# Down-projection weight-unit order, timing of the side-buffer loads, and moving the residual-square statistic from GpSimd to ScalarE and VectorE

A Trainium2 kernel in raw Bass, reviewed for correctness before it was run.

## The reference

~~~python
import math
import jax, jax.numpy as jnp
from jax import lax
import numpy as np
D_MODEL = 1024
BATCH = 1
SEQ = 512
DEPTH = 2
CHUNK = 64
N_MIXERS = 4
Q_BLOCK = 128
EPS = 1e-6
NEG_INF = -1e30
CONV_WIDTH = 3
MLA_HEADS = 16
MLA_Q_LORA = 256
MLA_KV_LORA = 256
MLA_NOPE = 64
MLA_ROPE = 32
MLA_V = 64
ROPE_THETA = 10000.0
GMLP_BLOCK = 128
GMLP_HALF = 2 * D_MODEL
GMLP_GROUPS = 8
GMLP_GC = GMLP_HALF // GMLP_GROUPS
SWA_WINDOW = 128
WIN_CHUNKS = SWA_WINDOW // CHUNK
WIN_KEYS = WIN_CHUNKS * CHUNK
SWA_Q_HEADS = 16
SWA_KV_HEADS = 4
SWA_GROUP = SWA_Q_HEADS // SWA_KV_HEADS
SWA_HD = 64
REL_BUCKETS = 32
REL_MAX_DIST = 128
FFN_HIDDEN = ((8 * D_MODEL + 3 * 256 - 1) // (3 * 256)) * 256
kernel_name = "hybrid_chunk_causal_interleaved_trunk"
def n_layers_of(m):
    return len(range(m, DEPTH, N_MIXERS))
def rms_norm(x, g):
    xf = x.astype(jnp.float32)
    y = xf * lax.rsqrt(jnp.mean(xf * xf, axis=-1, keepdims=True) + EPS)
    return (y * g.astype(jnp.float32)).astype(x.dtype)
def layer_norm(x, g, b):
    xf = x.astype(jnp.float32)
    mu = jnp.mean(xf, axis=-1, keepdims=True)
    xc = xf - mu
    y = xc * lax.rsqrt(jnp.mean(xc * xc, axis=-1, keepdims=True) + EPS)
    return (y * g.astype(jnp.float32) + b.astype(jnp.float32)).astype(x.dtype)
def rope_tables(seq, dim):
    inv = ROPE_THETA ** (-jnp.arange(0, dim, 2, dtype=jnp.float32) / dim)
    ang = jnp.arange(seq, dtype=jnp.float32)[:, None] * inv[None, :]
    return jnp.cos(ang), jnp.sin(ang)
def apply_rope(x, cos, sin):
    x1, x2 = jnp.split(x.astype(jnp.float32), 2, axis=-1)
    return jnp.concatenate([x1 * cos - x2 * sin, x2 * cos + x1 * sin], axis=-1).astype(x.dtype)
def t5_bucket(rel):
    half = REL_BUCKETS // 2
    max_exact = half // 2
    ret = jnp.where(rel > 0, half, 0)
    n = jnp.abs(rel)
    nf = jnp.maximum(n, 1).astype(jnp.float32)
    large = max_exact + (jnp.log(nf / max_exact) / math.log(REL_MAX_DIST / max_exact)
                         * (half - max_exact)).astype(jnp.int32)
    large = jnp.minimum(large, half - 1)
    return ret + jnp.where(n < max_exact, n, large)
def short_conv_mixer(h, w_in, conv_w, w_out):
    b_gate, c_gate, xt = jnp.split(h @ w_in, 3, axis=-1)
    z = c_gate * xt
    conv = lax.conv_general_dilated(
        z, conv_w[:, None, :], window_strides=(1,), padding=[(CONV_WIDTH - 1, 0)],
        dimension_numbers=('NWC', 'WIO', 'NWC'), feature_group_count=D_MODEL)
    return (b_gate * conv) @ w_out
def mla_mixer(h, w_dq, q_g, w_uq, w_dkv, kv_g, w_ukv, w_o):
    bsz, s, _ = h.shape
    cq = rms_norm(h @ w_dq, q_g)
    q = (cq @ w_uq).reshape(bsz, s, MLA_HEADS, MLA_NOPE + MLA_ROPE)
    q_nope, q_rope = q[..., :MLA_NOPE], q[..., MLA_NOPE:]
    ckv = h @ w_dkv
    c_kv = rms_norm(ckv[..., :MLA_KV_LORA], kv_g)
    kv = (c_kv @ w_ukv).reshape(bsz, s, MLA_HEADS, MLA_NOPE + MLA_V)
    k_nope, v = kv[..., :MLA_NOPE], kv[..., MLA_NOPE:]
    cos, sin = rope_tables(s, MLA_ROPE)
    q_rope = apply_rope(q_rope, cos[:, None, :], sin[:, None, :])
    k_rope = apply_rope(ckv[..., MLA_KV_LORA:], cos, sin)
    scale = (MLA_NOPE + MLA_ROPE) ** -0.5
    pos = jnp.arange(s)
    outs = []
    for j in range(s // Q_BLOCK):
        q0, q1 = j * Q_BLOCK, (j + 1) * Q_BLOCK
        kend = q1
        logits = (jnp.einsum('bqhd,bkhd->bhqk', q_nope[:, q0:q1], k_nope[:, :kend])
                  + jnp.einsum('bqhr,bkr->bhqk', q_rope[:, q0:q1], k_rope[:, :kend]))
        logits = logits.astype(jnp.float32) * scale
        mask = (pos[None, :kend] // CHUNK) <= (pos[q0:q1, None] // CHUNK)
        logits = jnp.where(mask[None, None], logits, NEG_INF)
        p = jax.nn.softmax(logits, axis=-1).astype(v.dtype)
        outs.append(jnp.einsum('bhqk,bkhd->bqhd', p, v[:, :kend]))
    o = jnp.concatenate(outs, axis=1).reshape(bsz, s, MLA_HEADS * MLA_V)
    return o @ w_o
def gmlp_mixer(h, w_in, ln_g, ln_b, w_s, b_s, w_out):
    bsz, s, _ = h.shape
    uv = jax.nn.gelu(h @ w_in)
    u, v = uv[..., :GMLP_HALF], uv[..., GMLP_HALF:]
    v = layer_norm(v, ln_g, ln_b)
    v = v.reshape(bsz, s // GMLP_BLOCK, GMLP_BLOCK, GMLP_GROUPS, GMLP_GC)
    t = jnp.arange(GMLP_BLOCK)
    mask = (t[None, :] // CHUNK) <= (t[:, None] // CHUNK)
    ws = jnp.where(mask[None], w_s, jnp.zeros_like(w_s))
    z = jnp.einsum('gts,bnsgc->bntgc', ws, v) + b_s.T[None, None, :, :, None]
    return (u * z.reshape(bsz, s, GMLP_HALF)) @ w_out
def window_keys(t):
    nc = t.shape[1]
    tp = jnp.concatenate([jnp.zeros_like(t[:, :WIN_CHUNKS - 1]), t], axis=1)
    return jnp.concatenate([tp[:, w:w + nc] for w in range(WIN_CHUNKS)], axis=2)
def swa_sink_mixer(h, w_qkv, sinks, w_o, rel_bias):
    bsz, s, _ = h.shape
    nc = s // CHUNK
    qkv = h @ w_qkv
    qw, kvw = SWA_Q_HEADS * SWA_HD, SWA_KV_HEADS * SWA_HD
    q = qkv[..., :qw].reshape(bsz, nc, CHUNK, SWA_KV_HEADS, SWA_GROUP, SWA_HD)
    k = qkv[..., qw:qw + kvw].reshape(bsz, nc, CHUNK, SWA_KV_HEADS, SWA_HD)
    v = qkv[..., qw + kvw:].reshape(bsz, nc, CHUNK, SWA_KV_HEADS, SWA_HD)
    kw, vw = window_keys(k), window_keys(v)
    logits = jnp.einsum('bcqhgd,bckhd->bchgqk', q, kw).astype(jnp.float32) * SWA_HD ** -0.5
    qi = jnp.arange(CHUNK)
    kj = jnp.arange(WIN_KEYS)
    rel = kj[None, :] - (WIN_CHUNKS - 1) * CHUNK - qi[:, None]
    bias = rel_bias[t5_bucket(rel)].astype(jnp.float32)
    bias = bias.transpose(2, 0, 1).reshape(SWA_KV_HEADS, SWA_GROUP, CHUNK, WIN_KEYS)
    logits = logits + bias[None, None]
    key_chunk = jnp.arange(nc)[:, None] - (WIN_CHUNKS - 1) + kj[None, :] // CHUNK
    valid = key_chunk >= 0
    logits = jnp.where(valid[None, :, None, None, None, :], logits, NEG_INF)
    sink = jnp.broadcast_to(
        sinks.astype(jnp.float32).reshape(SWA_KV_HEADS, SWA_GROUP)[None, None, :, :, None, None],
        logits.shape[:-1] + (1,))
    p = jax.nn.softmax(jnp.concatenate([logits, sink], axis=-1), axis=-1)[..., :-1]
    o = jnp.einsum('bchgqk,bckhd->bcqhgd', p.astype(vw.dtype), vw)
    return o.reshape(bsz, s, qw) @ w_o
def swiglu_ffn(h, w_gate, w_up, w_down):
    return (jax.nn.silu(h @ w_gate) * (h @ w_up)) @ w_down
def setup_inputs(seed: int = 0) -> dict:
    key = jax.random.key(seed)
    ks = iter(jax.random.split(key, 40))
    f32 = jnp.float32
    def w(shape, fan_in):
        return jax.random.normal(next(ks), shape, f32) * fan_in ** -0.5
    def gain(shape):
        return 1.0 + 0.05 * jax.random.normal(next(ks), shape, f32)
    na, nb, ncm, nd = (n_layers_of(m) for m in range(N_MIXERS))
    d = D_MODEL
    return {
        "x": jax.random.normal(next(ks), (BATCH, SEQ, d), f32),
        "norm_mix_g": gain((DEPTH, d)),
        "norm_ffn_g": gain((DEPTH, d)),
        "ffn_w_gate": w((DEPTH, d, FFN_HIDDEN), d),
        "ffn_w_up": w((DEPTH, d, FFN_HIDDEN), d),
        "ffn_w_down": w((DEPTH, FFN_HIDDEN, d), FFN_HIDDEN),
        "final_norm_g": gain((d,)),
        "rel_bias": 0.5 * jax.random.normal(next(ks), (REL_BUCKETS, SWA_Q_HEADS), f32),
        "conv_w_in": w((na, d, 3 * d), d),
        "conv_w": w((na, CONV_WIDTH, d), CONV_WIDTH),
        "conv_w_out": w((na, d, d), d),
        "mla_w_dq": w((nb, d, MLA_Q_LORA), d),
        "mla_q_norm_g": gain((nb, MLA_Q_LORA)),
        "mla_w_uq": w((nb, MLA_Q_LORA, MLA_HEADS * (MLA_NOPE + MLA_ROPE)), MLA_Q_LORA),
        "mla_w_dkv": w((nb, d, MLA_KV_LORA + MLA_ROPE), d),
        "mla_kv_norm_g": gain((nb, MLA_KV_LORA)),
        "mla_w_ukv": w((nb, MLA_KV_LORA, MLA_HEADS * (MLA_NOPE + MLA_V)), MLA_KV_LORA),
        "mla_w_o": w((nb, MLA_HEADS * MLA_V, d), MLA_HEADS * MLA_V),
        "gmlp_w_in": w((ncm, d, 2 * GMLP_HALF), d),
        "gmlp_ln_g": gain((ncm, GMLP_HALF)),
        "gmlp_ln_b": 0.02 * jax.random.normal(next(ks), (ncm, GMLP_HALF), f32),
        "gmlp_w_s": w((ncm, GMLP_GROUPS, GMLP_BLOCK, GMLP_BLOCK), GMLP_BLOCK),
        "gmlp_b_s": gain((ncm, GMLP_GROUPS, GMLP_BLOCK)),
        "gmlp_w_out": w((ncm, GMLP_HALF, d), GMLP_HALF),
        "swa_w_qkv": w((nd, d, (SWA_Q_HEADS + 2 * SWA_KV_HEADS) * SWA_HD), d),
        "swa_sinks": jax.random.normal(next(ks), (nd, SWA_Q_HEADS), f32),
        "swa_w_o": w((nd, SWA_Q_HEADS * SWA_HD, d), SWA_Q_HEADS * SWA_HD),
    }
def reference(x, norm_mix_g, norm_ffn_g, ffn_w_gate, ffn_w_up, ffn_w_down, final_norm_g,
              rel_bias, conv_w_in, conv_w, conv_w_out, mla_w_dq, mla_q_norm_g, mla_w_uq,
              mla_w_dkv, mla_kv_norm_g, mla_w_ukv, mla_w_o, gmlp_w_in, gmlp_ln_g, gmlp_ln_b,
              gmlp_w_s, gmlp_b_s, gmlp_w_out, swa_w_qkv, swa_sinks, swa_w_o):
    for i in range(DEPTH):
        m, j = i % N_MIXERS, i // N_MIXERS
        h = rms_norm(x, norm_mix_g[i])
        if m == 0:
            y = short_conv_mixer(h, conv_w_in[j], conv_w[j], conv_w_out[j])
        elif m == 1:
            y = mla_mixer(h, mla_w_dq[j], mla_q_norm_g[j], mla_w_uq[j], mla_w_dkv[j],
                          mla_kv_norm_g[j], mla_w_ukv[j], mla_w_o[j])
        elif m == 2:
            y = gmlp_mixer(h, gmlp_w_in[j], gmlp_ln_g[j], gmlp_ln_b[j], gmlp_w_s[j],
                           gmlp_b_s[j], gmlp_w_out[j])
        else:
            y = swa_sink_mixer(h, swa_w_qkv[j], swa_sinks[j], swa_w_o[j], rel_bias)
        x = x + y
        h = rms_norm(x, norm_ffn_g[i])
        x = x + swiglu_ffn(h, ffn_w_gate[i], ffn_w_up[i], ffn_w_down[i])
    return rms_norm(x, final_norm_g)
_drawn_inputs = setup_inputs
def setup_inputs(seed=0):
    import zlib
    import numpy as np
    out = dict(_drawn_inputs(seed))
    spreads = {}
    factors = {'mla_q_norm_g': 8.0, 'mla_kv_norm_g': 8.0}
    for name, (base, spread) in spreads.items():
        noise = np.random.default_rng([zlib.crc32(name.encode()), seed]).standard_normal(out[name].shape)
        drawn = base * np.exp(spread * noise) if base else spread * noise
        out[name] = __import__('jax').numpy.asarray(drawn.astype(out[name].dtype))
    for name, factor in factors.items():
        out[name] = (out[name] * factor).astype(out[name].dtype)
    return out
~~~

## The kernel before

This version passed the check below.

Parts that the change does not touch are left out, as marked.

~~~python
from contextlib import ExitStack
import concourse.bass as bass
from concourse import mybir
F32 = mybir.dt.float32
F32R = mybir.dt.float32r
ACT = mybir.ActivationFunctionType
ALU = mybir.AluOpType
ds = bass.ds
P = 128
EPS = 1e-6
X_BANK, X_BANKS = 3, 4
STAT_BANK = 7
OPS = 7
X_OF = [0, 1, 2, 3, 5, 4, 6]
def make_plan():
    shape = {
        "conv_in": (3, 8, [0, 1, 2], 3, [0, 1, 2]),
        "conv_out": (4, 2, [0, 1, 2, 3], 4, [0, 1, 2, 3]),
        "latent": (5, 1, [0, 1, 2, 3, 0], 5, [0, 1, 2, 3, 4]),
        "kv_up": (4, 1, [2, 3, 0, 1], 0, []),
        "q_up": (4, 1, [2, 3, 0, 1], 0, []),
        "mla_out": (4, 2, [0, 1, 2, 3], 4, [0, 1, 2, 3]),
# ... lines 23 to 51 left out
def trunk_kernel(nc, w, consts, out):
    x_dram = w["x"].rearrange("b s d -> (b s) d")
    out_dram = out.rearrange("b s d -> (b s) d")
    S, D = x_dram.shape
    F = w["ffn_w_gate"].shape[2]
    DC = D // P
    FC = F // P
    TB = S // P
    HEADS, NOPE, ROPE, VD = 16, 64, 32, 64
    QK = NOPE + ROPE
    HALF = ROPE // 2
    LORA = w["mla_w_dq"].shape[2]
    LC = LORA // P
    SCALE = float(QK) ** -0.5
    PAIRS = HEADS // 2
    GROUP = 4
    GROUPS = HEADS // GROUP
# ... lines 69 to 77 left out
    G_ROWS = at
    L_OFF = [P * j * (j + 1) // 2 for j in range(TB)]
    L_COLS = L_OFF[-1] + TB * P
    PT_OFF = {0: 0, 1: 512, 3: 896, 2: 1024}
    with ExitStack() as ctx:
        cursor = [0]
        ARENA = 207 * 1024
        arena = ctx.enter_context(nc.sbuf_tensor("arena", [P, ARENA // 4], F32))
# ... lines 86 to 115 left out
        _, TMP, TMP_END = place("tmp_region", [P, 3848], F32)
# ... lines 117 to 121 left out
        N = S // 2
# ... lines 123 to 150 left out
        LAT = DC
        FREE_HI, FREE_LO = HID + (LAT + 2 * LC) * S * 4, HL + (LAT + 2 * LC) * S * 4
# ... lines 153 to 174 left out
        KP = FC // 2
        UNITS = [(0, 2), (2, 2), (4, 2), (6, 2), (8, 2), (10, 1)]
        GROUPS_K = [(0, 4), (4, 4), (8, 3)]
        GROUP_UNITS = (2, 4, 6)
        assert sum(n for _, n in UNITS) == KP == sum(n for _, n in GROUPS_K)
        x_in_hid, _, e = place("x_in_hid", [P, 2, 2, 4, N], F32R, HID)
        side, SIDE, e = place("side", [P, KP, S], F32, e)
        w_in_side, _, e2 = place("w_in_side", [P, 2, 5, S], F32R, SIDE)
        assert e2 <= e
        o_nat, _, e = place("o_nat", [P, TB, D], F32, XG)
        x_sum, _, e = place("x_sum", [P, KP, N], F32, e)
        gain_row, _, e = place("gain_row", [P, D], F32, e)
        assert e <= XG_END
        xm_hi, _, _ = place("xm_hi", [P, DC, S], F32R, HL)
        chain_rest, _, e = place("chain_rest", [P, 3, S], F32, TMP)
        sq_back = chain_rest
        x_front, _, e = place("x_front", [P, 2, 3, N], F32R, e)
        gained, _, e = place("gained", [P, S], F32, e)
        assert e <= TMP_END
        low, sums, rec = (small[:, 8 * n:8 * n + 8].rearrange("p (b j) -> p b j", b=2) for n in range(3))
        inv_col, minus_inv = small[:, 0:TB], small[:, 4:4 + TB]
        ss_right, ss_left, part_c = small[:, 8:8 + TB], small[:, 16:16 + TB], small[:, 24:24 + TB]
        root_c, inv_c = small[:, 32:32 + TB], small[:, 40:40 + TB]
        ps = ctx.enter_context(nc.psum_tensor("ps", [P, 8, 512], F32))
        def sem(name):
            return ctx.enter_context(nc.semaphore(name))
        ident_in, tables_in, mix_in, gain_in = sem("ident_in"), sem("tables_in"), sem("mix_in"), sem("gain_in")
        x_in = [sem(f"x_in{c}") for c in range(4)]
        raw_in = [sem(f"raw_in{s}") for s in range(4)]
# ... lines 204 to 254 left out
            if not isinstance(value, int):
                eng.sem_inc(passed[eng.engine], 1)
        def chunked(m):
            return m.rearrange("(c p) n -> p c n", p=P)
        conv_in, conv_out = chunked(w["conv_w_in"][0]), chunked(w["conv_w_out"][0])
        w_dq, w_uq = chunked(w["mla_w_dq"][0]), chunked(w["mla_w_uq"][0])
        w_dkv, w_ukv, w_o = chunked(w["mla_w_dkv"][0]), chunked(w["mla_w_ukv"][0]), chunked(w["mla_w_o"][0])
        gates = [chunked(w["ffn_w_gate"][l]) for l in range(2)]
        ups = [chunked(w["ffn_w_up"][l]) for l in range(2)]
        downs = [chunked(w["ffn_w_down"][l]) for l in range(2)]
        EVERY = (0, 1)
        def last_square(i):
            return gained[:, :] if i == DC - 1 else sq_back[:, i - 4, :]
        BACK, BACK_BANK = [4, 5, 6, 7, 0, 1, 2, 3], [2, 3, 4, 5, 6, 7, 2, 3]
        PRODUCTS = [
            ("A11", "chain", 0, True, (0, 1), 0, inv_col),
            ("sum", "chain", 4, True, (2, 3), 1, inv_col),
            ("sum", "chain", 0, False, (0, 1), 1, minus_inv),
            ("sum", "side", 4, False, (0, 1), 1, inv_col),
            ("sum", "side", 0, False, (2, 3), 1, minus_inv),
            ("A12", "own", 6, True, (0, 1), 0, inv_col),
            ("A22", "chain", 0, False, (2, 3), 0, inv_col),
        ]
        LAST_P = OPS - 1
        UNIT_ORDER = list(range(36)) + [36, 39, 37, 40, 38, 41]
        UNIT_NO = {n: i + 1 for i, n in enumerate(UNIT_ORDER)}
        def hid_block(name, g):
            k0, n = GROUPS_K[g]
            odd, half = {"A11": (0, 0), "A12": (1, 0), "A21": (0, 1), "A22": (1, 1)}[name]
            return hid[:, 2 * k0 + odd:2 * (k0 + n):2, half * N:(half + 1) * N]
        def sum_block(g):
            k0, n = GROUPS_K[g]
            return x_sum[:, k0:k0 + n, :]
        def x_source(pos, g):
            return sum_block(g) if PRODUCTS[pos][0] == "sum" else hid_block(PRODUCTS[pos][0], g)
        def x_slot(g):
            return x_front if g == 2 else x_in_hid[:, g]
# ... lines 292 to 294 left out
        W_NS, USED_NS, SUM_NS, X_NS = 42, 41, 12, 21
# ... lines 296 to 304 left out
        def w_slot(n, part):
# ... lines 306 to 309 left out
            return wgt[:, part, n % 4, 0:count * S].rearrange("p (k m) -> p k m", m=S)
        def down_w_hi(eng, l, n):
            pos, u = divmod(n, 6)
            buffer = PRODUCTS[pos][1]
# ... lines 314 to 320 left out
            if pos == LAST_P and u >= 3:
                eng.wait_ge(dw_lo, W_NS * l + UNIT_NO[29])
            elif n >= 4:
                eng.wait_ge(dw_used, USED_NS * l + n - 3)
            nc.scalar.activation(w_slot(n, 0), w_buffer(buffer, u), ACT.Copy).then_inc(dw_hi, 1)
        def down_w_lo(eng, l, n):
            pos, u = divmod(n, 6)
            eng.wait_ge(dw_hi, W_NS * l + UNIT_NO[n])
            nc.vector.tensor_tensor(w_slot(n, 1), w_buffer(PRODUCTS[pos][1], u), w_slot(n, 0).bitcast(F32),
                                    ALU.subtract).then_inc(dw_lo, 1)
        def down_x_sum(eng, l, pos, g):
            if PRODUCTS[pos][0] != "sum":
# ... lines 333 to 342 left out
            nc.vector.tensor_tensor(sum_block(g), a, b, op).then_inc(dx_sum, 1)
        def down_x_hi(eng, l, pos, g):
            if pos == 0:
                eng.wait_ge(h_new, PAIRS_F * l + sum(GROUPS_K[g]))
            elif PRODUCTS[pos][0] == "sum":
                eng.wait_ge(dx_sum, SUM_NS * l + 3 * (pos - 1) + g + 1)
            if pos:
                eng.wait_ge(dw_used, USED_NS * l + 6 * (pos - 1) + GROUP_UNITS[g])
            nc.scalar.activation(x_slot(g)[:, 0], x_source(pos, g), ACT.Copy).then_inc(dx_hi, 1)
        def down_x_lo(eng, l, pos, g):
            eng.wait_ge(dx_hi, X_NS * l + 3 * pos + g + 1)
            nc.vector.tensor_tensor(x_slot(g)[:, 1], x_source(pos, g), x_slot(g)[:, 0].bitcast(F32),
# ... lines 355 to 466 left out
            chunk_products(name, 0, 0, early, ready, ready0)
            at = 4 if norm == 2 else 2
            chunk_products(name, 0, 1, early[:at], ready, ready0)
            if norm is not None:
                statistic(norm)
            chunk_products(name, 0, 1, early[at:], ready, ready0)
            chunk_products(name, 0, 0, late, ready, ready0)
            chunk_products(name, 0, 1, late, ready, ready0)
        X_POOL = DC - 3
        def squares_before(n):
            return (0, X_POOL, X_POOL + DC, X_POOL + 2 * DC, X_POOL + 3 * DC)[n]
        ROOT = {0: 0, 1: 1, 2: 2, 3: 5, 4: 6}
        SQ_NEW = [X_POOL, X_POOL + DC + 2]
        def mean_rows(part):
            nc.tensor.matmul(ps[:, STAT_BANK, :], mean[:, :], part, start=True, stop=True).then_inc(stat_done, 1)
        def mean_of_parts(hi, lo):
            nc.tensor.matmul(ps[:, STAT_BANK, :], mean_r[:, :], hi[:, :], start=True, stop=False)
            nc.tensor.matmul(ps[:, STAT_BANK, :], mean_r[:, :], lo[:, :], start=False, stop=True).then_inc(stat_done, 1)
        def statistic(norm):
            pe = nc.tensor
            pe.wait_ge(sq_added, squares_before(norm + 1))
            pe.wait_ge(inv_ready, ROOT[norm])
            mean_rows(sq_sum[:, :])
        def norm_rows(eng, n):
            if n % 2:
# ... lines 492 to 498 left out
        Q_BANK = [6, 7, 3, 6, 7, 3, 6, 7, 6, 7, 6, 7]
# ... lines 500 to 503 left out
        PAIRS_F = FC // 2
# ... lines 505 to 527 left out
        PART_SIZE, PART_DONE, USED_BEFORE = [1, 3, 1, 2], [1, 4, 5, 7], [1, 4, 6, 7]
        READY = [1, 4, 4, 4, 7, 5, 7]
# ... lines 530 to 546 left out
        def _(sp):
            def load_x(c):
                n = D // 4
                sp.dma_start(x_nat[:, :, c * n:(c + 1) * n],
                             x_dram.rearrange("(t p) d -> p t d", p=P)[:, :, c * n:(c + 1) * n]).then_inc(x_in[c], 16)
            sp.dma_start(ident, consts[:, 0:P]).then_inc(ident_in, 16)
            load_x(0)
            load_unit(sp, "conv_in", 0, 0)
# ... lines 555 to 558 left out
            def load_group(l, i, par):
                if isinstance(i, int):
                    sp.wait_ge(w_lo, U0[("conv_out", "mla_out")[l]] + 6 + 2 * par)
                else:
                    wait_apart(sp, op_lo, op_no(l, i, par, 0) - OPS)
                m = (gates, ups)[par][l]
                sp.dma_start(pair_raw[:, par, :, :], m[:, :, ds(i * (2 * P), 2 * P)]).then_inc(pair_in[par], 16)
            def load_down(l):
                for u in range(6):
                    if u % 2 == 0:
                        sp.wait_ge(op_lo, op_no(l, PAIRS_F - 1, 1, 0) + (0, OPS, OPS)[u // 2])
                    sp.dma_start(w_buffer("chain", u), down_rows(l, u, 0, 0)).then_inc(chain_in[u // 2], 16)
                sp.wait_ge(op_used, 2 * OPS * PAIRS_F * (l + 1))
                for u in range(6):
                    sp.dma_start(w_buffer("side", u), down_rows(l, u, 1, 1)).then_inc(side_in[u // 2], 16)
                for u in range(6):
                    sp.wait_ge(dx_sum, SUM_NS * l + 9 + (1, 1, 2, 2, 3, 3)[u])
                    sp.dma_start(w_buffer("own", u), down_rows(l, u, 1, 0)).then_inc(own_in[u // 2], 16)
            def spread_rope(g):
                sp.wait_ge(q_rot, g + 1)
                for k in range(GROUP):
                    hd = GROUP * g + k
                    first = (NOPE, 0)[hd % 2]
                    for n in range(2):
                        sp.dma_start(q_Ts[hd % 2][first + n * ROPE:first + (n + 1) * ROPE, hd // 2, :],
                                     q_turned[k * ROPE:(k + 1) * ROPE, g % 2, n, :]).then_inc(q_rope_in[hd // 2], 16)
            for name in shape:
                ub, n = shape[name][0:2]
                if name == "q_up":
                    sp.wait_ge(w_used, U0["latent"] + 2 * LC + 1)
                    sp.wait_ge(k_rope_done, 1)
                    for par in range(2):
                        rows_to = slice(NOPE, P) if par == 0 else slice(0, 2 * ROPE)
                        sp.dma_start(k_T[rows_to, par::2, :],
                                     k_rope[NOPE:P, :].unsqueeze(1).broadcast_to([2 * ROPE, PAIRS, S])).then_inc(k_rope_in, 16)
                for u in range(2 if name == "conv_in" else 0, ub):
                    if name == "latent" and u < 4:
                        sp.wait_ge(dw_lo, UNIT_NO[36 + u])
                    load_unit(sp, name, 0, u)
                if name == "q_up":
# ... lines 599 to 612 left out
            for t in range(TB):
                sp.wait_ge(out_final[0], t + 1)
                if t >= 2:
                    sp.wait_ge(out_final[1], t - 1)
                sp.dma_start(out_dram[t * P:(t + 1) * P, :], o_nat[:, t, :]).then_inc(stored, 16)
            sp.wait_ge(stored, 16 * TB)
        def latents(pool):
            pool.wait_ge(tile_done, 2)
            pool.dma_start(mask[:, :], consts[:, P:P + S]).then_inc(tables_in, 16)
            for n, table in enumerate((k_own, k_other)):
                pool.dma_start(table[:, :], consts[:, P + (n + 3) * S:P + (n + 4) * S]).then_inc(tables_in, 16)
            for n, table in enumerate((q_cos, q_sin)):
                pool.dma_start(table[:, :], consts[:, P + (n + 1) * S:P + (n + 2) * S]).then_inc(q_tables_in, 16)
        @block.gpsimd
        def _(pool):
            nc.gpsimd.memset(mean[:, :], 1.0 / D).then_inc(mean_set, 1)
            nc.gpsimd.memset(small[:, :], EPS).then_inc(mean_set, 1)
            nc.gpsimd.memset(z[:, 0:2], 0.0).then_inc(z_pad, 1)
            def load_gains(row, g):
                n = g.shape[0]
                pool.dma_start(gain_rows[row:row + n, :], g).then_inc(gain_in, 16)
            load_gains(rows["ffn0"], w["norm_ffn_g"].rearrange("l (r c) -> (l r) c", c=P))
            load_gains(rows["final"], w["final_norm_g"].rearrange("(r c) -> r c", c=P))
# ... lines 636 to 638 left out
            def add_square(m):
                pool.wait_ge(x_copied, m + 1)
                wait(pool, sq_added, m)
                nc.gpsimd.tensor_tensor(sq[:, :], xT[:, m, :], xT[:, m, :], ALU.mult).then_inc(sq_new, 1)
                pool.wait_ge(sq_new, m + 1)
                pool.wait_ge(sq_zero, 1)
                nc.gpsimd.tensor_tensor(sq_sum[:, :], sq_sum[:, :], sq[:, :], ALU.add).then_inc(sq_added, 1)
            def weight_sums(l, i, par):
                b = blocks(par)
                done = i * 4 + (4 * PAIRS_F * l + 2 * par)
                free = op_no(l, i, par, 0) - OPS
                wait(pool, pair_in[par], i * 16 + 16 * (PAIRS_F * l + 1))
                if not isinstance(free, int) or free >= 0:
                    wait(pool, op_lo, free + 4)
                    wait(pool, sum_done, done)
                nc.gpsimd.tensor_tensor(wide(w_sum, 0), b["A21"], b["A22"], ALU.add).then_inc(sum_done, 1)
                if not isinstance(free, int) or free >= 0:
                    wait(pool, op_lo, free + 4)
                    wait(pool, sum_ve, done)
                wait(pool, sum_done, done + 1)
                nc.gpsimd.tensor_tensor(wide(w_sum, 1), wide(w_sum, 0), b["A11"], ALU.subtract).then_inc(sum_done, 1)
            def ffn(l):
                with pool.Fori(1, PAIRS_F) as i:
                    for par in range(2):
                        weight_sums(l, i, par)
            nc.gpsimd.memset(sq_sum[:, :], 0.0).then_inc(sq_zero, 1)
            for m in range(X_POOL):
                add_square(m)
            def normalise(hd):
                par = hd % 2
                for n, js in enumerate(((3, 1), (2, 0))):
                    pool.wait_ge(rec_done, 2 * hd + n + 1)
                    for j in js:
                        blk = prob[:, par, L_OFF[j]:L_OFF[j] + (j + 1) * P]
                        ins = nc.gpsimd.tensor_scalar(blk, blk, rec[:, par, j:j + 1], 1.0, ALU.mult, ALU.mult)
                ins.then_inc(p_ready, 1)
            def o_weights_lo(u):
                v, s, _, _ = unit_numbers("mla_out", 0, u)
                pool.wait_ge(w_hi, v + 1)
                if u == 0:
                    pool.wait_ge(w_lo, v)
                nc.gpsimd.tensor_tensor(wgt_lo[:, s, :], raw[:, s, :], wgt_hi[:, s, :].bitcast(F32),
                                        ALU.subtract).then_inc(w_lo, 1)
            def down_sums(l):
                for pos, buffer, odd, half in ((1, "chain", 0, 1), (2, "chain", 1, 1), (4, "side", 0, 1), (6, "chain", 1, 0)):
                    if pos == 6 and l:
                        pool.dma_start(gain_row[:, :], w["final_norm_g"].unsqueeze(0).broadcast_to([P, D])
                                       ).then_inc(gain_row_in, 16)
                    for u in range(6):
                        pool.wait_ge(dw_lo, W_NS * l + UNIT_NO[6 * (2 if pos == 6 else pos - 1) + u])
                        pool.dma_start(w_buffer(buffer, u), down_rows(l, u, odd, half), accum_op=ALU.add
                                       ).then_inc({"chain": chain_added, "side": side_added}[buffer][u // 2], 16)
            def back_squares():
                count, made = squares_before(2), X_POOL + DC - 1
                for i in range(4):
                    pool.wait_ge(x_back, i + 1)
                    to = sq if i else sq_sum
                    if i:
                        pool.wait_ge(sq_added, count + i)
                    nc.gpsimd.tensor_tensor(to[:, :], xT[:, BACK[i], :], xT[:, BACK[i], :],
                                            ALU.mult).then_inc(sq_new if i else sq_added, 1)
                    if i:
                        pool.wait_ge(sq_new, made + i)
                        nc.gpsimd.tensor_tensor(sq_sum[:, :], sq_sum[:, :], sq[:, :], ALU.add).then_inc(sq_added, 1)
            weight_sums(0, 0, 0)
            ffn(0)
            down_sums(0)
            back_squares()
            latents(pool)
            for hd in range(HEADS):
                normalise(hd)
                if hd % 2 and 3 <= hd // 2 < 7:
                    o_weights_lo(hd // 2 - 3)
            weight_sums(1, 0, 0)
            ffn(1)
            down_sums(1)
        @block.scalar
        def _(sc):
            sc.dma_start(gain_rows[0:2 * DC, :],
                         w["norm_mix_g"].rearrange("l (r c) -> (l r) c", c=P)).then_inc(mix_in, 16)
# ... lines 719 to 727 left out
            def x_copy(m):
                sc.wait_ge(x_lo, m + 1)
                nc.scalar.activation(xT[:, m, :], ps[:, X_BANK + m % X_BANKS, :], ACT.Copy).then_inc(x_copied, 1)
            def front_unit_hi(u):
                sc.wait_ge(raw_in[u], 16)
# ... lines 733 to 750 left out
            for m, to in zip(range(X_POOL, DC), (c_r, x_r, y)):
                nc.scalar.activation(to[:, :], xT[:, m, :], ACT.Square).then_inc(sq_other, 1)
            prepare(sc, unit_hi, "conv_in", 0, 0)
            nc.scalar.preload_act_table_set("natural_log_exp_and_others")
# ... lines 755 to 775 left out
            def out_body(name, i):
                l = int(name == "mla_out")
                for u in range(4):
# ... lines 779 to 786 left out
                    if m > 1:
                        wait(sc, sq_added, squares_before(2 * l + 1) + m)
                    nc.scalar.activation((sq if m else sq_sum)[:, :], xT[:, m, :],
                                         ACT.Square).then_inc(sq_new if m else sq_added, 1)
                    if m % 2 == 0:
                        x_op_hi_of(l, c, 0, 0, 2)
# ... lines 793 to 855 left out
                nc.scalar.activation(o_nat[:, :, m * P:(m + 1) * P], ps[:, 2 + m % 2, :].rearrange("p (t f) -> p t f", t=TB),
                                     ACT.Copy).then_inc(h_copied, 1)
            def square_half(t, half):
                wait(sc, squared, TB * (1 - half) + t)
                to = (ss_left, ss_right)[half]
                nc.scalar.activation(sq[:, :], o_nat[:, t, half * S:(half + 1) * S], ACT.Square,
                                     accum_out=to[:, t:t + 1]).then_inc(squared, 1)
            def down(l):
                if l:
                    copy_h(0)
                    copy_h(1)
                down_x_hi(sc, l, 0, 2)
                for n in range(4, 36):
                    pos, r = divmod(n, 6)
                    if l and n in (5, 6, 7):
                        copy_h(2 * n - 8)
                        copy_h(2 * n - 7)
                    down_w_hi(sc, l, n)
                    if r == 5:
                        down_x_hi(sc, l, pos + 1, 0)
                    if r in (1, 3) and pos:
                        down_x_hi(sc, l, pos, (r + 1) // 2)
                    if l and n in (32, 35):
                        ts = PRODUCTS[(3, 4)[n == 35]][4]
                        sc.wait_ge(added, 8 * l + (4, 5)[n == 35])
                        for t in ts:
                            square_half(t, 1)
                for n in UNIT_ORDER[36:]:
                    down_w_hi(sc, l, n)
                    if n in (37, 38):
                        down_x_hi(sc, l, LAST_P, n - 36)
            def back_hi(i):
                m = BACK[i]
                sc.wait_ge(x_back, i + 1)
                sc.wait_ge(dx_lo, X_NS)
                nc.scalar.activation(xm_hi[:, m, :], xT[:, m, :], ACT.Copy,
                                     scale=gain[:, rows["mix1"] + m:rows["mix1"] + m + 1]).then_inc(x_hi, 1)
            def back_square(i):
                nc.scalar.activation(last_square(i), xT[:, BACK[i], :], ACT.Square).then_inc(back_squared, 1)
            ffn(0, 1)
            down(0)
            for i in range(4):
                back_hi(i)
            for u in range(2):
                sc.wait_ge(dw_used, 36 + u + 1)
                unit_hi(sc, "latent", 0, u)
            for i in range(4, DC):
                back_hi(i)
            sc.wait_ge(dw_lo, W_NS)
            for i in range(4, DC):
                back_square(i)
            sc.wait_ge(tile_done, 2)
            unit_hi(sc, "latent", 0, 2)
            def square(k, c):
                sc.wait_ge(w_used, U0["latent"] + (LC + 1) * k + c + 1)
                if k:
                    sc.wait_ge(stat_done, 4)
                nc.scalar.activation(lat_square[:, c, :], ps[:, (LC + 1) * k + c, :], ACT.Square).then_inc(lat_sq, 1)
            def latent_rows(k):
                sc.wait_ge(ms_done, k + 1)
                nc.scalar.activation(inv_lat[:, :], lat_mean[:, :], ACT.Ln).then_inc(log_done, 1)
# ... lines 917 to 926 left out
            unit_hi(sc, "latent", 0, 3)
            sc.wait_ge(sq_added, squares_before(3))
            for c in range(LC):
                square(0, c)
# ... lines 931 to 1032 left out
        def _(ve):
# ... lines 1034 to 1053 left out
            for n, part in enumerate((x_r, y)):
                ve.wait_ge(sq_other, n + 2)
                if n:
                    ve.wait_ge(sq_rest, n)
                nc.vector.tensor_tensor(c_r[:, :], c_r[:, :], part[:, :], ALU.add).then_inc(sq_rest, 1)
            ve.wait_ge(gain_turned, 2)
            nc.vector.tensor_copy(gain[:, 2 * DC:G_ROWS], ps[:, STAT_BANK, 2 * DC:G_ROWS]).then_inc(gain_ready, 1)
            ve.wait_ge(sq_added, X_POOL)
            ve.wait_ge(sq_rest, 2)
            nc.vector.tensor_tensor(c_r[:, :], c_r[:, :], sq_sum[:, :], ALU.add).then_inc(sq_rest, 1)
# ... lines 1064 to 1125 left out
            def residual(m, bank, used):
                wait(ve, w_used, used)
                nc.vector.tensor_tensor(chunk(xT, m), ps[:, bank, :], chunk(xT, m), ALU.add).then_inc(tile_free, 1)
            def x_op_lo_of(l, c, step, first, last):
                ve.wait_ge(x_op_split, 12 * l + 3 * c + step + 1)
                nc.vector.tensor_tensor(x_op_lo[:, c, first:last, :], stage[:, first + 1:last + 1, :],
                                        x_op_hi[:, c, first:last, :].bitcast(F32), ALU.subtract).then_inc(x_op_done, 1)
            def out_body(name, i):
                l = int(name == "mla_out")
                for u in range(4):
# ... lines 1136 to 1143 left out
                    def add_square():
                        if m:
                            n0 = squares_before(2 * l + 1)
                            ve.wait_ge(sq_new, SQ_NEW[l] + m)
                            ve.wait_ge(sq_added, n0 + m)
                            nc.vector.tensor_tensor(sq_sum[:, :], sq_sum[:, :], sq[:, :], ALU.add).then_inc(sq_added, 1)
                    residual(m, u, U0[name] + m + 1)
                    weights(m - 1)
# ... lines 1152 to 1176 left out
            def ffn(l, n_inv):
                def group(i, par, first=False, last=False):
# ... lines 1179 to 1201 left out
                    if early:
                        nc.vector.tensor_tensor(to[:, 3, 0:P], ps[:, b0 + 1, 0:P], s1[:, 0:P], ALU.add).then_inc(c11_done, 1)
                        nc.vector.tensor_tensor(to[:, 3, P:N], ps[:, b0 + 1, P:N], s1[:, P:N], ALU.add).then_inc(s1_read, 1)
                        nc.vector.tensor_tensor(u2, ps[:, b0 + 1, N:S], s1[:, :], ALU.add).then_inc(u2_done, 1)
                        weights(1)
                    else:
                        nc.vector.tensor_tensor(to[:, 3, :], ps[:, b0 + 1, 0:N], s1[:, :], ALU.add).then_inc(s1_read, 1)
                        weights(1)
                        wait(ve, s1_read, g + 1)
                        nc.vector.tensor_tensor(to[:, 3, :], ps[:, b0 + 1, N:S], to[:, 3, :], ALU.add).then_inc(c11_done, 1)
                    wait(ve, u2_done, g + 1)
                    if not early and not (last and par):
                        nc.vector.tensor_tensor(u2, ps[:, b0, N:S], u2, ALU.add).then_inc(u2_full, 1)
                        wait(ve, u2_full, g - 2 * l)
                    nc.vector.tensor_tensor(w_u3[:, :, :], ps[:, b0 + 2, :].rearrange("p (h n) -> p h n", h=2),
                                            u2.unsqueeze(1).broadcast_to([P, 2, N]), ALU.add).then_inc(w_u3_done, 1)
                    if nxt is None:
                        down_x_lo(ve, l, 0, 1)
# ... lines 1220 to 1225 left out
                    wait(ve, c11_done, g + 1)
                    nc.vector.tensor_tensor(to[:, 2, :], ps[:, b0 + 3, N:S], w_u3[:, 0, :], ALU.add).then_inc(c12_done, 1)
                    nc.vector.tensor_tensor(to[:, 0:2, :], ps[:, b0 + 2:b0 + 4, 0:N],
                                            w_u3[:, 1, :].unsqueeze(1).broadcast_to([P, 2, N]),
                                            ALU.add).then_inc(set_read, 1)
                    if nxt is not None:
                        weights(3)
# ... lines 1233 to 1250 left out
                for par in range(2):
                    group(PAIRS_F - 1, par, last=True)
            def add_product(l, pos, tiles=EVERY):
                _, _, bank, _, ts, half, scale = PRODUCTS[pos]
                if pos == 0:
# ... lines 1256 to 1260 left out
                for a in tiles:
# ... lines 1262 to 1264 left out
                    else:
                        ve.wait_ge(dw_used, USED_NS * l + 6 * (pos + 1))
                    out_half = o_nat[:, t, half * S:(half + 1) * S]
                    if l == 0 and pos in (0, 1, 2, LAST_P):
# ... lines 1269 to 1272 left out
                ins.then_inc(added, 1)
            def down(l):
                down_w_lo(ve, l, 2)
                spread = sq_sum[:, :].rearrange("p (t f) -> p t f", t=TB)
                nc.vector.tensor_tensor(spread, inv[:, :].rearrange("p (t f) -> p t f", t=TB),
                                        ident.unsqueeze(1).broadcast_to([P, TB, P]), ALU.mult).then_inc(inv_spread, 1)
                down_w_lo(ve, l, 3)
                ve.wait_ge(inv_spread, l + 1)
                nc.vector.reduce_sum(inv_col, spread, axis=mybir.AxisListType.X).then_inc(inv_picked, 1)
                down_x_lo(ve, l, 0, 2)
                ve.wait_ge(inv_picked, 2 * l + 1)
                nc.vector.tensor_scalar(minus_inv, inv_col, -1.0, None, ALU.mult).then_inc(inv_picked, 1)
                for n in range(4, 36):
                    pos, r = divmod(n, 6)
                    down_w_lo(ve, l, n)
                    if r == 4:
                        down_x_sum(ve, l, pos + 1, 0)
                    if r == 5:
                        down_x_lo(ve, l, pos + 1, 0)
                    if r in (0, 2):
                        down_x_sum(ve, l, pos, r // 2 + 1)
                    if r in (1, 3) and pos:
                        down_x_lo(ve, l, pos, (r + 1) // 2)
                    if r == 3 and pos:
                        add_product(l, pos - 1)
                for n in UNIT_ORDER[36:]:
                    down_w_lo(ve, l, n)
                    if n in (37, 38):
                        down_x_lo(ve, l, LAST_P, n - 36)
            def back_add(i):
                m = BACK[i]
                ve.wait_ge(back_turned, i + 1)
                nc.vector.tensor_tensor(xT[:, m, :], ps[:, BACK_BANK[i], :], xT[:, m, :], ALU.add).then_inc(x_back, 1)
            def back_lo(i):
                m = BACK[i]
                ve.wait_ge(x_hi, DC + i + 1)
                nc.vector.scalar_tensor_tensor(xg_lo[:, m, :], xT[:, m, :],
                                               gain[:, rows["mix1"] + m:rows["mix1"] + m + 1],
                                               xm_hi[:, m, :].bitcast(F32), ALU.mult, ALU.subtract).then_inc(x_lo, 1)
            ffn(0, 1)
            down(0)
            add_product(0, 5)
            for i in range(4):
                back_add(i)
            for i in range(4):
                back_lo(i)
            for u in range(2):
                unit_lo(ve, "latent", 0, u)
            for a in EVERY:
                add_product(0, LAST_P, (a,))
            for i in range(4, DC):
                back_add(i)
            for i in range(4, DC):
                back_lo(i)
            for i in range(4, DC):
                ve.wait_ge(back_squared, i - 3)
                ve.wait_ge(sq_added, squares_before(2) + i)
                nc.vector.tensor_tensor(sq_sum[:, :], sq_sum[:, :], last_square(i), ALU.add).then_inc(sq_added, 1)
            unit_lo(ve, "latent", 0, 2)
            L0, B0 = U0["latent"], T0["latent"]
            def v_copy(n):
                if n % TB == TB - 1:
                    ve.wait_ge(w_used, U0["kv_up"] + 2 * (n // TB) + 2)
                else:
                    ve.wait_ge(v_prod, v_count(n))
                nc.vector.tensor_copy(v_nat[:, n % TB, (n // TB) * 512:(n // TB + 1) * 512],
                                      ps[:, 4 + n % 3, :]).then_inc(v_out, 1)
            def add_squares(k):
                ve.wait_ge(lat_sq, LC * (k + 1))
                nc.vector.tensor_tensor(lat_square[:, 0, :], lat_square[:, 0, :], lat_square[:, 1, :],
                                        ALU.add).then_inc(lat_added, 1)
            def latent_mean(k):
                ve.wait_ge(stat_done, 4 + k)
                nc.vector.scalar_tensor_tensor(lat_mean[:, :], ps[:, STAT_BANK, :], float(D // LORA), lat_eps[:, :], ALU.mult,
                                               ALU.add).then_inc(ms_done, 1)
            def c_q_out(c):
                ve.wait_ge(lat_sq, LC + c + 1)
# ... lines 1350 to 1360 left out
            ve.wait_ge(stat_done, 3)
            nc.vector.tensor_scalar(lat_eps[:, :], ps[:, STAT_BANK, :], EPS, EPS, ALU.add, ALU.mult).then_inc(lat_eps_done, 1)
            add_squares(0)
            for c in range(LC):
# ... lines 1365 to 1388 left out
            ve.wait_ge(tile_free, B0 + LC + 1)
            nc.vector.tensor_tensor(k_rope[NOPE:P, :], k_rope[NOPE:P, :], rope_s[NOPE:P, :], ALU.add).then_inc(rope_step, 1)
            add_squares(1)
            ve.wait_ge(rope_step, 3)
# ... lines 1393 to 1423 left out
            def row_low(hd, ns=(0, 1, 2, 3)):
# ... lines 1425 to 1427 left out
                for n in ns:
                    j = (3, 1, 2, 0)[n]
                    W = (j + 1) * P
# ... lines 1431 to 1513 left out
        def _(pe):
# ... lines 1515 to 1815 left out
            def logits(hd):
# ... lines 1817 to 1819 left out
                for n, js in enumerate(((3,), (1,), (2, 0))):
                    if hd:
                        pe.wait_ge(s_read, 3 * (hd - 1) + n + 1)
                    for j in js:
                        W = (j + 1) * P
# ... lines 1825 to 1943 left out
_INS = ["x", "norm_mix_g", "norm_ffn_g", "ffn_w_gate", "ffn_w_up", "ffn_w_down", "final_norm_g", "conv_w_in",
# ... lines 1945 to 1960 left out
def kernel(**inputs):
# ... lines 1962 to 1966 left out
    for name in _INS:
        a = np.ascontiguousarray(inputs[name])
        arrays[f"in_{name}"] = a
        args[name] = nc.dram_tensor(f"in_{name}", a.shape, mybir.dt.from_np(a.dtype), kind="ExternalInput").ap()
# ... lines 1971 to 1973 left out
    consts = nc.dram_tensor("constants", table.shape, F32, kind="ExternalInput").ap()
    out = nc.dram_tensor("out", shape, F32, kind="ExternalOutput").ap()
# ... lines 1976 to 1979 left out
~~~

## The change

The change splits units 39 and 40 of the last down product earlier, because they go to `w_in_side` and need not wait for a PE slot. ScalarE and VectorE now walk one list, `UNIT_ORDER[4:]`. Side-buffer loads are held until the PE has used the matching chain units. The four squares that GpSimd computed after layer 0 become ScalarE `Square` activations added by VectorE, with the three `sq_back` slots used twice. `x_front` and `gained` move up by 32 bytes.

~~~diff
--- before.py
+++ after.py
@@ -187,9 +187,9 @@
         assert e <= XG_END
         xm_hi, _, _ = place("xm_hi", [P, DC, S], F32R, HL)
         chain_rest, _, e = place("chain_rest", [P, 3, S], F32, TMP)
         sq_back = chain_rest
-        x_front, _, e = place("x_front", [P, 2, 3, N], F32R, e)
+        x_front, _, e = place("x_front", [P, 2, 3, N], F32R, e + 32)
         gained, _, e = place("gained", [P, S], F32, e)
         assert e <= TMP_END
         low, sums, rec = (small[:, 8 * n:8 * n + 8].rearrange("p (b j) -> p b j", b=2) for n in range(3))
         inv_col, minus_inv = small[:, 0:TB], small[:, 4:4 + TB]
@@ -263,9 +263,11 @@
         ups = [chunked(w["ffn_w_up"][l]) for l in range(2)]
         downs = [chunked(w["ffn_w_down"][l]) for l in range(2)]
         EVERY = (0, 1)
         def last_square(i):
-            return gained[:, :] if i == DC - 1 else sq_back[:, i - 4, :]
+            if i == 0:
+                return sq_sum[:, :]
+            return gained[:, :] if i == DC - 1 else sq_back[:, (i - 1) % 4 if i < 4 else i - 4, :]
         BACK, BACK_BANK = [4, 5, 6, 7, 0, 1, 2, 3], [2, 3, 4, 5, 6, 7, 2, 3]
         PRODUCTS = [
             ("A11", "chain", 0, True, (0, 1), 0, inv_col),
             ("sum", "chain", 4, True, (2, 3), 1, inv_col),
@@ -275,9 +277,9 @@
             ("A12", "own", 6, True, (0, 1), 0, inv_col),
             ("A22", "chain", 0, False, (2, 3), 0, inv_col),
         ]
         LAST_P = OPS - 1
-        UNIT_ORDER = list(range(36)) + [36, 39, 37, 40, 38, 41]
+        UNIT_ORDER = list(range(35)) + [39, 35, 40, 36, 37, 38, 41]
         UNIT_NO = {n: i + 1 for i, n in enumerate(UNIT_ORDER)}
         def hid_block(name, g):
             k0, n = GROUPS_K[g]
             odd, half = {"A11": (0, 0), "A12": (1, 0), "A21": (0, 1), "A22": (1, 1)}[name]
@@ -475,9 +477,9 @@
         X_POOL = DC - 3
         def squares_before(n):
             return (0, X_POOL, X_POOL + DC, X_POOL + 2 * DC, X_POOL + 3 * DC)[n]
         ROOT = {0: 0, 1: 1, 2: 2, 3: 5, 4: 6}
-        SQ_NEW = [X_POOL, X_POOL + DC + 2]
+        SQ_NEW = [X_POOL, X_POOL + DC - 1]
         def mean_rows(part):
             nc.tensor.matmul(ps[:, STAT_BANK, :], mean[:, :], part, start=True, stop=True).then_inc(stat_done, 1)
         def mean_of_parts(hi, lo):
             nc.tensor.matmul(ps[:, STAT_BANK, :], mean_r[:, :], hi[:, :], start=True, stop=False)
@@ -569,8 +571,10 @@
                         sp.wait_ge(op_lo, op_no(l, PAIRS_F - 1, 1, 0) + (0, OPS, OPS)[u // 2])
                     sp.dma_start(w_buffer("chain", u), down_rows(l, u, 0, 0)).then_inc(chain_in[u // 2], 16)
                 sp.wait_ge(op_used, 2 * OPS * PAIRS_F * (l + 1))
                 for u in range(6):
+                    if u % 2 == 0:
+                        sp.wait_ge(dw_used, USED_NS * l + 6 + u + 2)
                     sp.dma_start(w_buffer("side", u), down_rows(l, u, 1, 1)).then_inc(side_in[u // 2], 16)
                 for u in range(6):
                     sp.wait_ge(dx_sum, SUM_NS * l + 9 + (1, 1, 2, 2, 3, 3)[u])
                     sp.dma_start(w_buffer("own", u), down_rows(l, u, 1, 0)).then_inc(own_in[u // 2], 16)
@@ -687,24 +691,11 @@
                     for u in range(6):
                         pool.wait_ge(dw_lo, W_NS * l + UNIT_NO[6 * (2 if pos == 6 else pos - 1) + u])
                         pool.dma_start(w_buffer(buffer, u), down_rows(l, u, odd, half), accum_op=ALU.add
                                        ).then_inc({"chain": chain_added, "side": side_added}[buffer][u // 2], 16)
-            def back_squares():
-                count, made = squares_before(2), X_POOL + DC - 1
-                for i in range(4):
-                    pool.wait_ge(x_back, i + 1)
-                    to = sq if i else sq_sum
-                    if i:
-                        pool.wait_ge(sq_added, count + i)
-                    nc.gpsimd.tensor_tensor(to[:, :], xT[:, BACK[i], :], xT[:, BACK[i], :],
-                                            ALU.mult).then_inc(sq_new if i else sq_added, 1)
-                    if i:
-                        pool.wait_ge(sq_new, made + i)
-                        nc.gpsimd.tensor_tensor(sq_sum[:, :], sq_sum[:, :], sq[:, :], ALU.add).then_inc(sq_added, 1)
             weight_sums(0, 0, 0)
             ffn(0)
             down_sums(0)
-            back_squares()
             latents(pool)
             for hd in range(HEADS):
                 normalise(hd)
                 if hd % 2 and 3 <= hd // 2 < 7:
@@ -864,14 +855,18 @@
                 if l:
                     copy_h(0)
                     copy_h(1)
                 down_x_hi(sc, l, 0, 2)
-                for n in range(4, 36):
+                for n in UNIT_ORDER[4:]:
                     pos, r = divmod(n, 6)
                     if l and n in (5, 6, 7):
                         copy_h(2 * n - 8)
                         copy_h(2 * n - 7)
                     down_w_hi(sc, l, n)
+                    if pos == LAST_P:
+                        if n in (37, 41):
+                            down_x_hi(sc, l, LAST_P, (37, 41).index(n) + 1)
+                        continue
                     if r == 5:
                         down_x_hi(sc, l, pos + 1, 0)
                     if r in (1, 3) and pos:
                         down_x_hi(sc, l, pos, (r + 1) // 2)
@@ -879,30 +874,30 @@
                         ts = PRODUCTS[(3, 4)[n == 35]][4]
                         sc.wait_ge(added, 8 * l + (4, 5)[n == 35])
                         for t in ts:
                             square_half(t, 1)
-                for n in UNIT_ORDER[36:]:
-                    down_w_hi(sc, l, n)
-                    if n in (37, 38):
-                        down_x_hi(sc, l, LAST_P, n - 36)
             def back_hi(i):
                 m = BACK[i]
                 sc.wait_ge(x_back, i + 1)
                 sc.wait_ge(dx_lo, X_NS)
                 nc.scalar.activation(xm_hi[:, m, :], xT[:, m, :], ACT.Copy,
                                      scale=gain[:, rows["mix1"] + m:rows["mix1"] + m + 1]).then_inc(x_hi, 1)
             def back_square(i):
-                nc.scalar.activation(last_square(i), xT[:, BACK[i], :], ACT.Square).then_inc(back_squared, 1)
+                if 4 <= i < DC - 1:
+                    sc.wait_ge(sq_added, squares_before(2) + i - 2)
+                nc.scalar.activation(last_square(i), xT[:, BACK[i], :], ACT.Square).then_inc(back_squared if i else sq_added, 1)
             ffn(0, 1)
             down(0)
             for i in range(4):
                 back_hi(i)
             for u in range(2):
                 sc.wait_ge(dw_used, 36 + u + 1)
                 unit_hi(sc, "latent", 0, u)
+            sc.wait_ge(dw_lo, W_NS)
+            for i in range(4):
+                back_square(i)
             for i in range(4, DC):
                 back_hi(i)
-            sc.wait_ge(dw_lo, W_NS)
             for i in range(4, DC):
                 back_square(i)
             sc.wait_ge(tile_done, 2)
             unit_hi(sc, "latent", 0, 2)
@@ -1281,11 +1276,15 @@
                 nc.vector.reduce_sum(inv_col, spread, axis=mybir.AxisListType.X).then_inc(inv_picked, 1)
                 down_x_lo(ve, l, 0, 2)
                 ve.wait_ge(inv_picked, 2 * l + 1)
                 nc.vector.tensor_scalar(minus_inv, inv_col, -1.0, None, ALU.mult).then_inc(inv_picked, 1)
-                for n in range(4, 36):
+                for n in UNIT_ORDER[4:]:
                     pos, r = divmod(n, 6)
                     down_w_lo(ve, l, n)
+                    if pos == LAST_P:
+                        if n in (37, 41):
+                            down_x_lo(ve, l, LAST_P, (37, 41).index(n) + 1)
+                        continue
                     if r == 4:
                         down_x_sum(ve, l, pos + 1, 0)
                     if r == 5:
                         down_x_lo(ve, l, pos + 1, 0)
@@ -1294,16 +1293,16 @@
                     if r in (1, 3) and pos:
                         down_x_lo(ve, l, pos, (r + 1) // 2)
                     if r == 3 and pos:
                         add_product(l, pos - 1)
-                for n in UNIT_ORDER[36:]:
-                    down_w_lo(ve, l, n)
-                    if n in (37, 38):
-                        down_x_lo(ve, l, LAST_P, n - 36)
             def back_add(i):
                 m = BACK[i]
                 ve.wait_ge(back_turned, i + 1)
                 nc.vector.tensor_tensor(xT[:, m, :], ps[:, BACK_BANK[i], :], xT[:, m, :], ALU.add).then_inc(x_back, 1)
+            def square_add(i):
+                ve.wait_ge(back_squared, i)
+                ve.wait_ge(sq_added, squares_before(2) + i)
+                nc.vector.tensor_tensor(sq_sum[:, :], sq_sum[:, :], last_square(i), ALU.add).then_inc(sq_added, 1)
             def back_lo(i):
                 m = BACK[i]
                 ve.wait_ge(x_hi, DC + i + 1)
                 nc.vector.scalar_tensor_tensor(xg_lo[:, m, :], xT[:, m, :],
@@ -1315,20 +1314,20 @@
             for i in range(4):
                 back_add(i)
             for i in range(4):
                 back_lo(i)
+            add_product(0, LAST_P, (0,))
             for u in range(2):
                 unit_lo(ve, "latent", 0, u)
-            for a in EVERY:
-                add_product(0, LAST_P, (a,))
+            for i in range(1, 4):
+                square_add(i)
+            add_product(0, LAST_P, (1,))
             for i in range(4, DC):
                 back_add(i)
             for i in range(4, DC):
                 back_lo(i)
             for i in range(4, DC):
-                ve.wait_ge(back_squared, i - 3)
-                ve.wait_ge(sq_added, squares_before(2) + i)
-                nc.vector.tensor_tensor(sq_sum[:, :], sq_sum[:, :], last_square(i), ALU.add).then_inc(sq_added, 1)
+                square_add(i)
             unit_lo(ve, "latent", 0, 2)
             L0, B0 = U0["latent"], T0["latent"]
             def v_copy(n):
                 if n % TB == TB - 1:
~~~

## The check

The check is the build for the chip, then a run in the instruction-level simulator with its race detector on. The run must end, and the outputs must be finite and agree with the reference within bounds. The ways it can end:

A. it passes
B. a data race: two accesses to the same memory (SBUF, PSUM or DRAM) that nothing orders, a PSUM bank conflict among them
C. a semaphore race: a wait that different increments can meet, or an increment or clear that is not ordered with a wait and can change what the wait sees
D. deadlock or hang: instructions wait on each other for ever, whether the build finds the cycle, the simulator stops, or the run times out
E. NaN or inf turns up in an output or on the way
F. wrong values: finite, but they differ from the reference by more than the check allows
G. a read of memory that was never written or still holds another tile's data, or an access out of bounds
H. the build refuses the kernel: no space, an operand or instruction that the hardware rules do not allow, or a check of the builder such as low-precision accumulation
I. the chip stops the program with an error

## The review, before the run

**Unit numbering.** The new order ends 34, 39, 35, 40, 36, 37, 38, 41. So `UNIT_NO` is 39→36, 35→37, 40→38, 36→39, 37→40, 38→41, 41→42. Both engines iterate the same list, and `down_w_lo` waits `dw_hi` at `UNIT_NO[n]`. SP's latent loads wait `dw_lo` at 39, 40, 41, 36. The last value is smaller, but SP has already passed 41, so raw slot 3 is free. Safe.

**Weight slots.** Units 35 to 38 use slots 3, 0, 1, 2 and wait `dw_used` 32, 33, 34, 35, which are the uses of units 31 to 34. Units 39 to 41 wait `UNIT_NO[29]` = 30, the last read of the side buffer. Safe.

**Deadlock around unit 39.** It needs the pos 6 accumulation into chain u=3. Pool reaches that after waits no higher than `UNIT_NO[23]` = 24, well before position 36. PE needs unit 35 at `dw_lo` 37. Nothing before that needs PE to have used unit 35. `down_x_hi(LAST_P, 2)` waits `dw_used` 36 only after unit 41 has been split. No cycle.

**x groups.** `dx_hi` and `dx_lo` still count pos 6 as 19, 20, 21, after units 35, 37 and 41. The `continue` stops LAST_P units from triggering the `r` branches. `back_hi`'s wait on `dx_lo` 21 now follows every weight split, which is stricter than before.

**Side loads.** The waits are `dw_used` 8, 10, 12 above 41·l. Units 6 to 11 need only chain data, which SP has already issued and Pool accumulates. Side is first needed at unit 18. No cycle.

**Statistic counts.** `squares_before(2)` is 13. `back_square(0)` writes `sq_sum` and makes `sq_added` 14. `square_add(1..7)` make 15 to 21, and `squares_before(3)` is 21. `back_squared` skips i=0, so `ve.wait_ge(back_squared, i)` matches. `sq_new` loses three increments, and `SQ_NEW[1]` drops from 15 to 12 to match.

**Reused square slots.** i=1, 2, 3 and i=4, 5, 6 share `sq_back` 0, 1, 2. The wait for i=4 is `sq_added` 15, exactly `square_add(1)`. i=5 and i=6 wait 16 and 17. The chain data under `sq_back` is finished at `dw_lo` 42, and that wait now stands before the first square.

**sq_sum.** VectorE's `spread` and `reduce_sum` use it early in `down`. The later `inv_picked` wait and `dw_lo` 42 order ScalarE's overwrite after them.

**sq in layer 1.** The m=1 write carries no wait of its own. ScalarE has already waited for `sq_added` above 13, so VectorE's last read of `sq` is behind it.

**Engine order at the end of layer 0.** ScalarE runs `back_hi` 0–3, latent 0–1, squares 0–3, `back_hi` 4–7, squares 4–7. VectorE does `square_add` 1–3 before `back_add` 4–7, and squares 4–6 wait only on those adds. No cycle. `added` still gains eight in layer 0. Adding LAST_P tile 0 earlier reads one bank while PE may write the next; the Trainium skill's PSUM page says different banks do not collide.

**Numerics.** `Square` replaces a multiply, and the order of summation is unchanged.

**Least trusted.** The 32-byte shift is one: sizes give 6144+32+6144+2048 = 14368 of 15392 bytes, so space is fine, but other tenants of `tmp_region` are not shown. `gained` newly covers bytes 14336–14368. The other is Pool reaching `latents` without its `x_back` waits. `tile_done` 2 still guards it, apparently marking the end of PE's last product. The old `x_back` wait stopped at 4, before the remaining `o_nat` reads, so the tables are unlikely to lie there. PE's use of `UNIT_NO` is also unseen; the latent waits on `dw_used` 37 and 38 imply natural order there.

Chances: A 74%, B 9%, C 3%, D 6%, E 1%, F 4%, G 1%, H 1%, I 1%.

Forecast: A

## The result

The version passed the check. It also gave the right result on a Trainium2 chip.

## Which parts matter

Each of these was run through the same check:

- the change without its part at lines 691 to 868 (from `def back_squares():`) of the kernel before: failed with a data race ("RaceCondition: Single-core race (core 0) / READ(raw_55) without proper synchronization with prior op WRITE(raw_55) that updates chain_added1 to 96, but this READ only waited on chain_added1 >= 64. The prior op is SDMA packets on SWDGE queue 0 (qPoolDynamic) engines 0,1,2,3,4,5,6,7,8,9,10,11,12,13,14,15 (#26 on engine 0). / Prior Instruction I-534 :  PL DMACopy wait:S[dw_lo]>=16 out=[dt.float32@raw_55_set+3072:[[4096, 128], [512, 2], [1, 512]]] in=[dt.float32@in_ffn_w_down_set+1703936:[[1024, 128], [262144, 2], [1, 512]]] queue=qPoolDynamic mode=Copy oob_")
- the change without its part at lines 874 to 894 (from `if r == 5:`) of the kernel before: was refused by the build ("IndexError: list index out of range /   line 706, in trunk_kernel: @block.scalar /   line 887, in _: down(0)")
- the change without its part at lines 1306 to 1330 (from `def back_lo(i):`) of the kernel before: deadlocked ("DeadlockException: Deadlock detected! / simulate(): machine quiescent with 22 timeline(s) still parked — deadlock: /   core 0 I-1336: parked on SemWait { wait: SyncWait { sync_type: semaphore, id: 130, ant_name: Some("sq_added"), wait_mode: sem_ge_imm, wait_value: Some(15), wait_reg: None }, receive_overhead_ns: 8 }")

## Why

The change touches places where pieces of code that depend on each other had to move together, and in the full version they do. Each run with a part left out breaks at least one of them.

**One list for both engines.** `down_w_lo` waits `eng.wait_ge(dw_hi, W_NS * l + UNIT_NO[n])`. That count means "unit n is split" only if ScalarE walks units in `UNIT_ORDER`. Unit 39 is now the 36th unit on both engines, since both use `for n in UNIT_ORDER[4:]`.

With lines 691 to 868 left out, ScalarE goes back to `range(4, 36)`, so its 36th increment is unit 35. In that run Pool's `back_squares` also returns, and since the separate tail loop is gone ScalarE never splits units 36 to 41. The run reported a data race on a buffer whose writer was waiting "S[dw_lo]>=16". That is Pool's position 6 accumulation for u=3: `UNIT_NO[15]` is 16. Offset 3072 is three units of 2 × 512 elements, and the source row, 1703936 / 1024 = 1664, is chunk 13.

This accumulation takes `chain_added1` to 96; the read had waited only for 64. The report does not name the reader. Everything fits VectorE's low split of unit 39, let through by the wrong 36th increment. In the full change ScalarE reads u=3 for unit 39 first.

**The last product ends the loop body early.** Units 36 to 41 now pass through the shared body. `if pos == LAST_P:` with `continue` keeps them out of the `r` branches.

With lines 874 to 894 left out, unit 41 has r = 5 and calls `down_x_hi(sc, l, pos + 1, 0)`, with position 7 in a seven-entry `PRODUCTS`. The build stopped with "list index out of range".

**The reused square slots.** ScalarE writes squares 1, 2, 3 into `sq_back` slots 0, 1, 2, then squares 4, 5, 6 into the same slots. `squares_before(2)` is 5 + 8 = 13. `back_square(0)` writes `sq_sum` and makes `sq_added` 14, and `square_add(1)`, `(2)`, `(3)` make 15, 16, 17.

`sc.wait_ge(sq_added, squares_before(2) + i - 2)` asks for 15, 16 and 17 at i = 4, 5, 6: each is the add that read the old contents.

With lines 1306 to 1330 left out, ScalarE reaches `back_square(4)` with `sq_added` at 14 and parks on 15, as the tool printed. VectorE passes its old code as far as its i = 4 add, which asks for 17. No increment comes, because the adds for 1 to 3 are gone.

**Before the first square.** `sq_back` is `chain_rest`, which by its size holds the chain rows beyond the eight chunks of units 0 to 3. `sc.wait_ge(dw_lo, W_NS)` now precedes all eight squares, so the last split has read those rows. The waits in `back_hi` on `x_back` and on `dx_lo` 21, which ScalarE passes earlier, also follow that split in VectorE's program order. No run left the `dw_lo` wait after the first four squares, so whether the check needs it there is not shown.

**Counts that shrank with the Pool code.** Pool gave three `sq_new` increments in `back_squares`. Without them the total before layer 1 is 5 + 7 = 12, and `SQ_NEW[1]` becomes `X_POOL + DC - 1` = 12. The old 15 would have left VectorE waiting in layer 1. Not run.

**Not settled.** No run removes on its own the side-load waits, the 32-byte move of `x_front` and `gained`, the slot waits of units 39 to 41, or the earlier `add_product(0, LAST_P, (0,))`; the last of these went out only together with the adds of squares 1 to 3. That they do no harm is shown by the pass; whether the result needs them is not shown.

## On a chip

The version gave the right result on a Trainium2 chip, so nothing is open for that run. The Trainium skill's PSUM page says that two engines on one bank and 32-partition quadrant at the same time raise an error and can return wrong data. The split `add_product` calls are one changed place where PE and VectorE timing in PSUM moves, and the PE code that orders them is left out above.

## The review in hindsight

The forecast was right. Three of its steps are the ones the partial runs confirm. "Both engines iterate the same list" is what the data race shows. "The `continue` stops LAST_P units from triggering the `r` branches" is what the build error shows. "The wait for i=4 is `sq_added` 15, exactly `square_add(1)`" is the very value the deadlock parked on. The Pool argument for unit 39, with waits no higher than `UNIT_NO[23]` = 24, also agrees with the pass.

It spent its last doubt on the 32-byte shift, on Pool reaching `latents` earlier and on PE's unseen use of `UNIT_NO`. No run isolates any of these, and the full version passes with them. For the first the review settled only the space, 14368 of 15392 bytes, and left other tenants of the region open; for the second it leaned mainly on `tile_done`. It found no fault, and neither the check nor the chip run showed one.

## What to carry to other kernels

When one semaphore counts items that two engines walk in an agreed order, a reorder must reach the loop that makes the increments and every place that turns an item into a count; if that loop keeps the old order, a wait can be met by the wrong item and a buffer can be read before its DMA has landed. When a separate tail loop is folded into a main loop, check which branches of the main body the tail items now enter. When scratch slots are used twice, work out the count at which each old content has been read and find the instruction that makes it: if that instruction goes and nothing else makes the count, the wait never ends.
